# A change to a kernel

A Trainium2 kernel in Tile. Each change is traced through the code before it is run; then its result is given, and at the end why.

## The inputs

From the reference program:

~~~python
D_MODEL = 1024
BATCH = 1
SEQ = 512
DEPTH = 1
HEAD_DIM = 64
A_HEADS = 6
A_BRANCHES = ((128, 1), (512, 4), (2048, 16))
B_HEADS = 4
B_KEY_DIM = 32
B_VAL_DIM = 64
B_GATE_RANK = 16
B_GATE_TAU = 16.0
B_CHUNK = 16
C_HEADS = 6
C_BLOCK = 256
C_TOPK = 3
C_QCHUNK = 16
REL_BUCKETS = 32
REL_MAX_DIST = 2048
D_FF = 4 * D_MODEL
EPS = 1e-6
NEG_INF = -1e30
A_WIDTH = A_HEADS * HEAD_DIM
B_QK = B_HEADS * B_KEY_DIM
B_WIDTH = B_HEADS * B_VAL_DIM
C_WIDTH = C_HEADS * HEAD_DIM
MIX_WIDTH = A_WIDTH + B_WIDTH + C_WIDTH
IN_SIZES = (A_WIDTH, A_WIDTH, A_WIDTH, B_QK, B_QK, B_WIDTH, B_WIDTH, B_GATE_RANK, C_WIDTH, C_WIDTH, C_WIDTH)
IN_WIDTH = sum(IN_SIZES)
kernel_name = "hybrid_dilated_gla_moba_block"
_drawn_inputs = setup_inputs
def setup_inputs(seed: int = 0) -> dict:
    key = jax.random.key(seed)
    ks = jax.random.split(key, 14)
    f32 = jnp.float32
    nrm = lambda k, shape, s: (jax.random.normal(k, shape, f32) * s)
    return {
        "x": nrm(ks[0], (BATCH, SEQ, D_MODEL), 1.0),
        "norm1_w": 1.0 + nrm(ks[1], (DEPTH, D_MODEL), 0.02),
        "w_in": nrm(ks[2], (DEPTH, D_MODEL, IN_WIDTH), D_MODEL ** -0.5),
        "gla_w_a2": nrm(ks[3], (DEPTH, B_GATE_RANK, B_QK), B_GATE_RANK ** -0.5),
        "gla_b_a": nrm(ks[4], (DEPTH, B_QK), 0.1),
        "gla_norm_w": 1.0 + nrm(ks[5], (DEPTH, B_WIDTH), 0.02),
        "w_out": nrm(ks[6], (DEPTH, MIX_WIDTH, D_MODEL), MIX_WIDTH ** -0.5),
        "norm2_w": 1.0 + nrm(ks[7], (DEPTH, D_MODEL), 0.02),
        "w_ff1": nrm(ks[8], (DEPTH, D_MODEL, D_FF), D_MODEL ** -0.5),
        "w_ff2": nrm(ks[9], (DEPTH, D_FF, D_MODEL), D_FF ** -0.5),
        "rel_bias": nrm(ks[10], (REL_BUCKETS, A_HEADS + C_HEADS), 0.2),
        "final_norm_w": 1.0 + nrm(ks[11], (D_MODEL,), 0.02),
    }
def setup_inputs(seed=0):
    import zlib
    import numpy as np
    out = dict(_drawn_inputs(seed))
    spreads = {}
    factors = {'norm1_w': 3.58,
     'gla_b_a': 4.015,
     'gla_norm_w': 8.0,
     'norm2_w': 10.307,
     'final_norm_w': 8.026,
     'rel_bias': 3.944}
    for name, (base, spread) in spreads.items():
        noise = np.random.default_rng([zlib.crc32(name.encode()), seed]).standard_normal(out[name].shape)
        drawn = base * np.exp(spread * noise) if base else spread * noise
        out[name] = __import__('jax').numpy.asarray(drawn.astype(out[name].dtype))
    for name, factor in factors.items():
        out[name] = (out[name] * factor).astype(out[name].dtype)
    return out
~~~

## The kernel

This version passes the check below. Parts that the changes do not touch are left out, as marked.

~~~python
import math
from contextlib import ExitStack
import numpy as np
import concourse.bass as bass
import concourse.tile as tile
from concourse import mybir
from concourse._compat import with_exitstack
F32 = mybir.dt.float32
F32R = mybir.dt.float32r
I32 = mybir.dt.int32
AF = mybir.ActivationFunctionType
OP = mybir.AluOpType
AX = mybir.AxisListType
S = 512
D = 1024
KT = D // 128
NT = S // 128
NB = S // 128
EPS = 1e-6
BIG = 1e30
LEVELS = (64, 32, 16, 8, 4, 2, 1)
KBS = ((2,), (1, 3), (0,))
KO = (3, 4, 0, 1, 2, 5, 6, 7)
TAU = 1.0 / 16.0
LC, LT, LW, LN, WARM = 1.0, 0.5, 1.0, 0.0, 9
SWITCH = 0.2
BIGS, SLOTS, WPAIRS = 25, 52, 5
NC = 4
O_ORDER = (0, 1, 3, 5, 2, 4, 6)
PRODUCTS = ((0, "X", True, ((0, 0),)), (1, "Y", True, ((0, 0),)), (3, "Z", True, ((1, 1),)), (5, "Z", False, ((0, 1),)),
            (2, "X", False, ((0, 1),)), (4, "X", False, ((1, 1),)), (6, "X", False, ((1, 0),)))
class Op:
    def __init__(self, eng, method, args, kw):
        self.eng, self.method, self.args, self.kw = eng, method, args, kw
        self.out = args[0]
        outs = [args[0]]
        inner = [a for a in list(args[1:]) + [v for k, v in kw.items() if k != "accum_out"] if isinstance(a, bass.AP)]
        if kw.get("accum_out") is not None:
            outs.append(kw["accum_out"])
        if method == "tensor_tensor_reduce":
            outs.append(inner.pop())
        self.outs = [o.tensor.name for o in outs]
        self.ins = [a.tensor.name for a in inner] + (self.outs if "accum_op" in kw else [])
        n = 1
        for c in args[0].shape[1:]:
# ... lines 46 to 60 left out
        elif eng == "scalar":
            few = sum(a.shape[-1] == 1 and n > 4 for a in inner) + ("accum_out" in kw)
            self.cost = 0.09 + n / 1200 + 0.093 * few
        elif eng == "vector":
# ... lines 65 to 76 left out
    def __init__(self, name):
        self.name = name
    def __getattr__(self, method):
        return lambda *args, **kw: Op(self.name, method, args, kw)
class Any:
    def __init__(self, *ops, late=None):
        self.ops = ops
        self.late = late or {}
PE, ACT, DVE, POOL, SP = (Engine(n) for n in ("tensor", "scalar", "vector", "gpsimd", "sync"))
class Plan:
    LAT = 0.12
    def __init__(self, nc, resources):
        self.nc = nc
        self.clock = dict(tensor=0.0, scalar=0.0, vector=0.0, gpsimd=0.0, sync=0.0, dge=0.0, dma=0.0)
        self.ready = {}
        self.done = {}
        self.free = {k: [0.0] * n for k, n in resources.items()}
        self.streams = []
        self.now = 0.0
        self.mode = None
    def spawn(self, gen, prio=0):
        self.streams.append(dict(gen=gen, prio=prio, item=None, at=self.now, sent=None, n=len(self.streams)))
    def fire(self, key, t=None):
        self.done[key] = self.now if t is None else t
    def give(self, res):
        self.free[res].append(self.now)
    def start(self, op, at):
        return max([self.clock[op.eng], at] + [self.ready.get(n, 0.0) for n in op.ins])
    def issue(self, op, at):
        getattr(getattr(self.nc, op.eng), op.method)(*op.args, **op.kw)
        t = self.start(op, at)
        end = t + op.cost
        if op.mode:
            end += SWITCH * (self.mode not in (None, op.mode))
            self.mode = op.mode
        self.clock[op.eng] = end
        if op.method == "dma_start":
            if "accum_op" in op.kw:
                self.clock["dma"] = max(self.clock["dma"], end + 1.0) + op.size / op.rate
                end = self.clock["dma"] + 3.0
            else:
                self.clock["dge"] = max(self.clock["dge"], t) + 0.47
                self.clock["dma"] = max(self.clock["dma"], self.clock["dge"] + 0.65) + op.size / op.rate
                end = self.clock["dma"] + 2.0
        for n in op.outs:
            self.ready[n] = max(self.ready.get(n, 0.0), end + self.LAT)
        return end
    def best(self, st):
        def end(o):
            return self.start(o, st["at"]) + o.cost + st["item"].late.get(o.eng, 0.0)
        return min(st["item"].ops, key=end) if isinstance(st["item"], Any) else st["item"]
    def run(self):
        while self.streams:
            cand, moved = None, False
            for st in list(self.streams):
                while True:
# ... lines 133 to 141 left out
                    if isinstance(it, tuple):
# ... lines 143 to 147 left out
                        elif kind == "wait":
                            if key not in self.done:
                                break
                            st["at"] = max(st["at"], self.done[key])
                        else:
                            if not self.free[key]:
                                break
                            t = min(self.free[key])
# ... lines 156 to 165 left out
            if cand is None:
                if moved:
                    continue
                if self.streams:
                    raise RuntimeError("streams wait for ever")
                return
            t, _, _, st, o = cand
            end = 0.0
            for x in o if isinstance(o, list) else [o]:
                end = max(end, self.issue(x, t))
            st["item"], st["sent"] = None, end
@with_exitstack
def hybrid_block_kernel(ctx: ExitStack, tc: tile.TileContext, xT_d, x_d, w0_d, wv_d, wqk_d, wo_d, w1_d, w2_d,
                        nw_d, ba_d, wa2_d, gw_d, fw_d, rb_d, oh_d, cst_d, lm_d, out_d):
    nc = tc.nc
    consts = ctx.enter_context(tc.tile_pool(name="consts", bufs=1))
    wp = ctx.enter_context(tc.tile_pool(name="wp", bufs=BIGS))
    sp = ctx.enter_context(tc.tile_pool(name="sp", bufs=1))
    dr = ctx.enter_context(tc.tile_pool(name="dr", bufs=1, space=bass.MemoryType.DRAM))
    ps = ctx.enter_context(tc.tile_pool(name="ps", bufs=2, space=bass.MemoryType.PSUM))
    ctx.enter_context(tc.manual_schedule())
    BANKS = dict(mm=2, s=2, pt=2, o=1, g=1)
    plan = Plan(nc, dict(BANKS, raw=3, rawv=5, rawo=8, w=WPAIRS, big=BIGS, raw2=3, part=5, lev=4, xp=2))
    spawn, fire, give = plan.spawn, plan.fire, plan.give
    late = dict(copy=LC, tt=LT)
    def slot(name, dt=F32, shape=(128, 512)):
        return sp.tile(list(shape), dt, name=name, tag="slot", bufs=SLOTS)
    def big(name, dt=F32, shape=(128, 1024)):
        return wp.tile(list(shape), dt, name=name, tag="big", bufs=BIGS)
    def small(name, shape):
        return sp.tile(list(shape), F32, name=name, tag="small_" + "_".join(map(str, shape)), bufs=16 if shape[1] <= 2 else 3)
    def bank(tag, name):
        return ps.tile([128, 512], F32, name=name, tag=tag, bufs=BANKS[tag])
    def f32(ap):
        return ap.bitcast(F32)
    def copy(out, src):
        return Any(ACT.activation(out, src, AF.Copy), DVE.tensor_copy(out, src), late=dict(vector=late["copy"]))
    def tt(out, a, b, op, dve=None):
        return Any(DVE.tensor_tensor(out, a, b, op=op), POOL.tensor_tensor(out, a, b, op=op),
                   late=dict(vector=late["tt"] if dve is None else dve))
    nw = consts.tile([128, 2, KT], F32)
    nw2 = consts.tile([128, KT], F32)
    nnw = consts.tile([128, KT], F32)
    hsel = consts.tile([128, 4], F32)
    bav = consts.tile([128, 1], F32)
    ones = consts.tile([128, 128], F32)
    eps = consts.tile([128, 1], F32)
    rstd = consts.tile([128, NT], F32)
    nrstd = consts.tile([128, NT], F32)
    cst, smask, misc = slot("cst"), slot("smask"), slot("misc")
    ident, flip, bmask = cst[:, 0:128], cst[:, 128:256], cst[:, 256:512]
    rb, wa2, gw = misc[:, 0:128], misc[:, 128:256], misc[:, 256:512]
    lmask = slot("lmask", I32, (128, len(LEVELS), 64))
    oneh = [slot("oneh", shape=(128, 320)) for _ in range(2)]
    alT = slot("alT", shape=(128, 512))
    xT = [slot("xT") for _ in range(KT)]
    tab = dr.tile([12, 640], F32, name="tab")
    R, Rn8, ssx = slot("R"), slot("Rn8"), slot("ssx")
    xh = [slot("xh", F32R) for _ in range(KT)]
    xl = [slot("xl", F32R) for _ in range(KT)]
    w0 = []
    pieces = []
    loaded = {}
    VB = {}
    raws = {}
    def piece(key, src, n=1024):
        pieces.append((key, src, n))
    def fetch():
        for key, src, n in pieces:
            if key[0] == "x":
                yield SP.dma_start(xT[key[1]], src)
                fire(("x", key[1]))
                continue
            if key[0] == "x3":
                x3[key[1:]] = slot("x3")
                yield SP.dma_start(x3[key[1:]], src)
                continue
            if key == "o":
                yield from fetch_o()
                continue
            if key == "v":
                yield from fetch_v()
                continue
            yield ("take", "raw")
            yield ("take", "big")
            raw = raws[key] = big("wraw")
            yield SP.dma_start(raw[:, :n], src)
            fire(("raw", key))
    def parts(key, src, n=1024):
        yield ("take", "w")
        yield ("take", "big")
        yield ("take", "big")
        hi = big("wh", F32R)
        lo = big("wl", F32R)
        loaded[key] = (hi, lo)
        if key[0] == units[0]:
            for c in (slice(0, 512), slice(512, 1024)):
                yield ACT.activation(hi[:, c], src[:, c], AF.Copy)
            for c in (slice(0, 512), slice(512, 1024)):
                yield DVE.tensor_tensor(lo[:, c], src[:, c], f32(hi[:, c]), op=OP.subtract)
            fire(("w", key))
            return
        if key == ("0", 0):
            for c in (slice(0, 272), slice(272, n)):
                yield DVE.tensor_copy(hi[:, c], src[:, c])
        else:
            yield ACT.activation(hi[:, :n], src[:, :n], AF.Copy)
        fire(("wh", key))
        yield DVE.tensor_tensor(lo[:, :n], src[:, :n], f32(hi[:, :n]), op=OP.subtract)
        fire(("w", key))
    def give_w():
        give("w")
        give("big")
        give("big")
    def cut():
        for key, src, n in pieces:
            if key[0] in ("x", "x3"):
                continue
            if key == "v":
                yield from cut_v()
                yield ("prio", 3)
                continue
            if key == "o":
                yield from cut_o()
                continue
            yield ("wait", ("raw", key))
            yield from parts(key, raws.pop(key), n)
            give("raw")
            give("big")
    def v_plus(n, ip, t, q):
        yield POOL.dma_start(t, wv_d[q[1], 2 * q[0] + ip], accum_op=OP.add)
        VB[n, ip] = t
        fire(("vB", n, ip))
    def fetch_v():
        for n, q, more in ((0, (0, 0), None), (1, (1, 0), None), (3, (0, 0), (0, 1)), (5, (1, 1), None), (4, (0, 1), (1, 1))):
            for ip in range(2):
                yield ("take", "rawv")
                yield ("take", "big")
                VB[n, ip] = t = big("wraw")
                yield SP.dma_start(t, wv_d[q[1], 2 * q[0] + ip])
                if more:
                    spawn(v_plus(n, ip, t, more), 3)
                else:
                    fire(("vB", n, ip))
    def cut_v():
        for n, *_ in PRODUCTS:
            if n == 2:
                yield ("prio", 0.8)
            for ip in range(2):
                yield ("wait", ("vB", n, ip))
                t = VB[n, ip]
                yield from parts(("v", n, ip), t)
                if n in (3, 2):
                    spawn(v_plus(*((2, ip, t, (1, 1)) if n == 3 else (6, ip, t, (1, 0)))), 3)
# ... lines 320 to 322 left out
    def x_sums():
        def block(t, m):
            return t[:, m * 256:(m + 1) * 256]
        def parts_of(n, src, scaled=True):
            yield ("take", "xp")
# ... lines 328 to 339 left out
            fire(("xs", n))
        yield ("wait", ("xl", 7))
        yield ("take", "big")
        s = big("xs")
# ... lines 344 to 362 left out
    def o_plus(n, ip, t, qs):
        for q in qs:
            yield POOL.dma_start(t, wo_d[q[0], q[1], ip], accum_op=OP.add)
        VB["o", n, ip] = t
        fire(("oB", n, ip))
    def fetch_x3():
        for t in range(NT):
            if t % 2 == 0:
                yield ("wait", ("qk", 4 + t // 2))
            for half in range(2):
                x3[t, half] = slot("x3")
                yield SP.dma_start(x3[t, half], x_d[t * 128:(t + 1) * 128, half * 512:half * 512 + 512])
                fire(("x3", t, half))
    def fetch_o():
        for n, q, more in ((0, (0, 0), None), (1, (1, 0), None), (5, (1, 1), None), (4, (0, 1), ((1, 1),))):
            for ip in range(2):
                yield ("take", "rawo")
                yield ("take", "big")
                VB["o", n, ip] = t = big("wraw")
                yield SP.dma_start(t, wo_d[q[0], q[1], ip])
                if more:
                    spawn(o_plus(n, ip, t, more), 3)
                else:
                    fire(("oB", n, ip))
    def cut_o():
        for n in O_ORDER:
            if n == 6:
                yield ("prio", 0.4)
            for ip in range(2):
                yield ("wait", ("oB", n, ip))
                t = VB["o", n, ip]
                yield from parts(("o", n, ip), t)
                if n in (0, 3, 2):
                    m, q = {0: (3, (0, 1)), 3: (2, (1, 1)), 2: (6, (1, 0))}[n]
                    spawn(o_plus(m, ip, t, (q,)), 3)
                else:
                    give("rawo")
                    give("big")
            fire(("o cut", n))
    XS = {}
    units = [(i, c) for c in range(NC) for i in (1, 2)]
    quads = {}
    B = {}
    def quad_d(u, q, ip):
        return (w1_d if u[0] == 1 else w2_d)[u[1], q[0], q[1], ip]
# ... lines 408 to 422 left out
    def give_raw():
        give("big")
        give("raw2")
    def sums_ff(u, ip):
        def plus(t, q):
            yield POOL.dma_start(t, quad_d(u, q, ip), accum_op=OP.add)
        def add(a, b):
            yield DVE.tensor_tensor(a, a, b, op=OP.add)
        def made(n, t):
            B[u, n, ip] = t
            fire(("B", u, n, ip))
        def done(n):
            yield ("wait", ("cut", u, n, ip))
        def loaded_(n):
            yield ("wait", ("quad", u, n, ip))
            return quads[u, n, ip]
# ... lines 439 to 454 left out
        else:
# ... lines 456 to 477 left out
            else:
                yield from done(5)
                yield from plus(b22, (0, 1))
                made(4, b22)
        yield from done(2)
        yield from plus(t, (1, 0))
        made(6, t)
# ... lines 485 to 487 left out
    def give_after(u, n, ip):
        def stream():
            yield ("wait", ("cut", u, n, ip))
            give_raw()
        spawn(stream(), 0)
    def fewer():
        for _ in range(2):
            yield ("take", "w")
    def cut_ff():
        for u in units:
            for o, (n, *_) in enumerate(PRODUCTS):
# ... lines 499 to 506 left out
                    yield ("prio", 1.5 + o)
                for ip in range(2):
                    yield ("wait", ("B", u, n, ip))
                    yield from parts((u, n, ip), B[u, n, ip])
                    fire(("cut", u, n, ip))
                    if n in (1, 4, 6):
                        give_raw()
    def scaled_x(k):
        yield ("wait", ("x", k))
        for c in (slice(0, 256), slice(256, 512)) if k == 0 else (slice(0, 512),):
            yield ACT.activation(xh[k][:, c], xT[k][:, c], AF.Copy, scale=nw[:, 0, k:k + 1])
        fire(("xh", k))
        if k == 0:
            yield ("wait", ("wh", ("0", 0)))
        yield DVE.scalar_tensor_tensor(xl[k], xT[k], nw[:, 0, k:k + 1], f32(xh[k]), op0=OP.mult, op1=OP.subtract)
        fire(("xl", k))
        sq = ssx if k == 0 else slot("sq")
        if k:
            yield ("wait", ("ssx", k - 1))
        yield ACT.activation(sq, xT[k], AF.Square)
        if k:
            yield DVE.tensor_tensor(ssx, ssx, sq, op=OP.add)
        fire(("ssx", k))
    def newton(y, m, t):
        yield DVE.tensor_tensor(t, y, y, op=OP.mult)
        yield DVE.scalar_tensor_tensor(t, t, -0.5, m, op0=OP.mult, op1=OP.mult)
        yield DVE.scalar_tensor_tensor(y, t, 1.5, y, op0=OP.add, op1=OP.mult)
    def rsqrt(y, m, t):
        yield ACT.activation(y, m, AF.Ln)
        yield ACT.activation(y, y, AF.Exp, scale=-0.5)
        yield from newton(y, m, t)
    def load_small():
        yield ("wait", ("xh", 1))
        for t, d in ((cst, cst_d[:, 0:512]), (smask, cst_d[:, 512:1024]), (hsel, cst_d[:, 1024:1028]), (rb[:34, :12], rb_d),
                     (bav, ba_d), (wa2[:16], wa2_d)):
            yield POOL.dma_start(t, d)
        for i in range(2):
            yield POOL.dma_start(oneh[i][:34], oh_d[:, i * 320:(i + 1) * 320])
        fire("consts")
        spawn(bias_table(oneh), 1)
        yield POOL.dma_start(lmask, lm_d)
        yield POOL.dma_start(gw, bass.AP(tensor=gw_d.tensor, offset=gw_d.offset, ap=[[0, 128], [1, 256]]))
    def row_scale():
        yield ("wait", "first6")
# ... lines 551 to 554 left out
        yield [PE.matmul(rsp[:, 2 * t:2 * t + 2], ssx[:, t * 128:(t + 1) * 128], ones[:, :2], start=True, stop=True)
               for t in range(NT)]
        ss = small("ss", (128, NT))
        yield DVE.tensor_scalar(ss[:, :, None], rsp[:, :2 * NT].rearrange("p (t c) -> p t c", c=2)[:, :, :1], 1.0 / D, EPS,
                                op0=OP.mult, op1=OP.add)
        give("mm")
        yield ("wait", "consts")
        tmp = small("tmp4", (128, NT))
        yield from rsqrt(rstd, ss, tmp)
        yield DVE.tensor_scalar(nrstd, rstd, -1.0, None, op0=OP.mult)
# ... lines 565 to 570 left out
        yield PE.matmul(rps, ones, diag, start=True, stop=True)
# ... lines 572 to 577 left out
    def bias_table(oneh):
        yield ("wait", "R")
        for i in range(2):
            yield ("take", "s")
            vt = bank("s", "vt")
            yield PE.matmul(vt[:, :320], rb, oneh[i], start=True, stop=True)
            vals = slot("vals", shape=(12, 320))
            yield DVE.tensor_copy(vals, vt[:12, :320])
            give("s")
            yield POOL.dma_start(tab[:, i * 320:(i + 1) * 320], vals)
        fire("tab")
    vB = [slot(f"vB{i}", shape=(128, 2, 256)) for i in range(2)]
    vS = {}
    st = {}
    G = {}
    gated = [0, 0]
    mf, mh, ml = [None] * 4, [None] * 4, [None] * 4
    MS = {}
    def mix_out(k, src, res):
        i = KO.index(k)
        m = i % 4
        lo_, hi_ = src[:, :256], src[:, 256:]
        def parts_of(n, s):
            hi, lo = (x[m] for x in MS[n])
            yield ACT.activation(hi, s, AF.Copy)
            yield DVE.tensor_tensor(lo, s, f32(hi), op=OP.subtract)
            fire(("m", n, m))
        def blocks(n):
            if n in (2, 3):
                MS[n] = []
                for _ in range(2):
                    yield ("take", "big")
                    t = big("ms", F32R)
                    MS[n].append([t[:, j * 256:(j + 1) * 256] for j in range(4)])
            elif n not in MS:
                MS[n] = [[t[:, j] for t in [slot("ms", F32R, (128, 2, 256)) for _ in range(2)] for j in range(2)] for _ in range(2)]
        if i < 4:
            mf[m] = slot("mf")
            yield ACT.activation(mf[m], src, AF.Copy)
            give(res)
            fire(("mf", m))
            yield from blocks(0)
            yield from parts_of(0, mf[m][:, :256])
            yield ("prio", 2)
            yield ("wait", "late mix")
            yield from blocks(4)
            s = slot("md")[:, :256]
            yield DVE.tensor_tensor(s, mf[m][:, :256], mf[m][:, 256:], op=OP.subtract)
            yield from parts_of(4, s)
            return
        mh[m] = slot("mh", F32R)
        ml[m] = slot("ml", F32R)
        yield ACT.activation(mh[m], src, AF.Copy)
        fire(("m", 1, m))
        yield DVE.tensor_tensor(ml[m], src, f32(mh[m]), op=OP.subtract)
        fire(("m", 6, m))
        yield ("wait", ("mf", m))
        if m == 0:
            for n in (3, 2):
                yield from blocks(n)
            fire("late mix")
        else:
            yield ("wait", "late mix")
        yield from blocks(5)
        if m < 3:
            yield ("prio", 2)
        t = slot("md", shape=(128, 2, 256))
        s, f = t[:, 0], t[:, 1]
        yield DVE.tensor_tensor(s, mf[m][:, 256:], hi_, op=OP.subtract)
        yield from parts_of(3, s)
        yield DVE.tensor_tensor(s, s, mf[m][:, :256], op=OP.subtract)
        yield DVE.tensor_tensor(f, s, lo_, op=OP.add)
        give(res)
        yield from parts_of(5, f)
        yield from parts_of(2, s)
# ... lines 653 to 657 left out
    def first():
        for k in range(KT):
            yield ("wait", ("xh", k))
            yield ("wait", ("wh", ("0", k)))
            wh, wl = loaded.pop(("0", k))
            for i, (xx, ww) in enumerate(((xh[k], wh), (xl[k], wh), (xh[k], wl))):
                if i:
                    yield ("wait", (("xl", k), ("w", ("0", k)))[i - 1])
                kw = dict(start=(k == 0 and i == 0), stop=(k == KT - 1 and i == 2))
                yield ([PE.matmul(acc_v[t][:, :272], xx[:, t * 128:(t + 1) * 128], ww[:, :272], **kw) for t in range(NT)]
# ... lines 668 to 672 left out
    def gla():
# ... lines 674 to 689 left out
        yield PE.matmul(zps, wa2, alT, start=True, stop=True)
        ab = slot("ab")
        la = slot("la")
        yield ACT.activation(ab, zps, AF.Abs, bias=bav)
        yield DVE.tensor_scalar(la, zps, bav, 0.0, op0=OP.add, op1=OP.min)
# ... lines 695 to 697 left out
        yield DVE.tensor_tensor(kB, acc_k, R, op=OP.mult)
# ... lines 699 to 702 left out
        yield ACT.activation(ab, ab, AF.Exp, scale=-1.0)
        yield ACT.activation(ab, ab, AF.Ln, bias=1.0)
        yield DVE.tensor_tensor(la, la, ab, op=OP.subtract)
        b = slot("b")
        yield DVE.tensor_tensor_scan(b, smask, la, 0.0, op0=OP.mult, op1=OP.add)
# ... lines 708 to 712 left out
        for h in range(4):
            yield POOL.memset(attn[h], 0.0)
        for l0 in range(0, len(LEVELS), 2):
            pair = list(enumerate(LEVELS))[l0:l0 + 2]
# ... lines 717 to 723 left out
            for i, (li, L) in enumerate(pair):
                kq = lev.pop(li)
                for n in range(NB):
                    for h in range(4):
# ... lines 728 to 730 left out
                                             c.rearrange("p (m l) -> p m l", l=2 * L)[:, :, L:], start=True, stop=True))
            yield ops
            for i, (li, L) in enumerate(pair):
                give("lev")
                m = 64 // L
                mk = lmask[:, li, :].rearrange("p (m l) -> p m l", l=L)[:, None, :, :].to_broadcast([128, NB, m, L])
                for h, r in enumerate(("s", "s", "pt", "pt")):
                    o4 = attn[h].rearrange("p n (m l) -> p n m l", l=2 * L)[:, :, :, L:]
                    src = lp[h][:, i * 256:i * 256 + 256].rearrange("p (n m l) -> p n m l", n=NB, l=L)
                    if L >= 32:
                        for j in range(m):
                            rows = slice(2 * L * j, 2 * L * j + L)
                            yield ACT.activation(o4[rows, :, j], src[rows, :, j], AF.Copy)
                    else:
                        yield DVE.copy_predicated(o4, mk, src)
                    if li == pair[-1][0]:
                        give(r)
        fire("attn")
        yield ("wait", "carry")
# ... lines 750 to 769 left out
        for i in range(2):
# ... lines 771 to 773 left out
            yield ACT.activation(sq, of, AF.Square)
            m8, y8, t8 = (small(x, (128, 8)) for x in ("m8", "y8", "t8"))
            yield DVE.tensor_reduce(m8, sq.rearrange("p (g v) -> p g v", v=64), axis=AX.X, op=OP.add)
            yield DVE.tensor_scalar(m8, m8, 1.0 / 64.0, EPS, op0=OP.mult, op1=OP.add)
            yield from rsqrt(y8, m8, t8)
# ... lines 779 to 788 left out
        for li, L in enumerate(LEVELS):
# ... lines 790 to 807 left out
        yield ACT.activation(ek, ek, AF.Exp, scale=TAU)
        yield DVE.tensor_tensor(ek, kB, ek, op=OP.mult)
# ... lines 810 to 812 left out
        yield ACT.activation(eq, b, AF.Exp, scale=TAU)
        yield DVE.tensor_tensor(eq, qB, eq, op=OP.mult)
        qk = slot("qk")
        yield DVE.tensor_tensor(qk, qB, kB, op=OP.mult)
# ... lines 817 to 850 left out
    def attention():
        yield ("wait", "tab")
        yield ("wait", "attn")
        for p in range(6):
# ... lines 855 to 860 left out
            P = []
# ... lines 862 to 901 left out
    def turn(P, kbs, key):
        for qb in range(min(kbs), NB):
            yield ("wait", (*key, qb))
        yield ("take", "pt")
        pt = bank("pt", "ptp")
# ... lines 907 to 909 left out
        for kb in kbs:
            off[kb] = n
            for qb in range(kb, NB):
                ops.append(PE.transpose(pt[:, n:n + 128], P[qb][:, kb * 128:(kb + 1) * 128], flip))
                n += 128
        yield ops
# ... lines 916 to 920 left out
    def values():
        for ps_ in ((0, 1), (2, 3), (4,), (5,)):
# ... lines 923 to 932 left out
            for p, po in zip(ps_, pos):
                for kbs in KBS:
                    th = [st.pop(("th", p, e, kbs))[0] for e in range(2)]
                    n = 0
                    for kb in kbs:
                        w_ = slice(n, n + 512 - 128 * kb)
                        n = w_.stop
                        for e in range(2):
                            rows = slice(64 * e, 64 * e + 64)
                            v = vS[p // 3, kb][:, p % 3 * 128 + 64 * e:p % 3 * 128 + 64 * e + 64]
                            ops.append(PE.matmul(po[rows, 128 * kb:], v, th[e][:, w_], start=(kb == 2), stop=(kb == 0),
                                                 skip_group_check=True))
            yield ops
            for p, po, r in zip(ps_, pos, "og"):
                spawn(mix_out(p if p < 3 else p + 2, po, r), 1)
    def softmax(P, s, nb, key, last):
        mn, z, rz = (small(x, (128, 1)) for x in ("mn", "z", "rz"))
        yield DVE.tensor_tensor_reduce(P, s, nb, 1.0, 3e38, OP.add, OP.min, mn)
        if last:
            give(last)
        yield ACT.activation(P, P, AF.Exp, bias=mn, scale=-1.0, accum_out=z)
        yield DVE.reciprocal(rz, z)
        yield Any(DVE.tensor_scalar(P, P, rz, None, op0=OP.mult), ACT.activation(P, P, AF.Copy, scale=rz),
                  late=dict(vector=LN))
        fire(key)
    def turned(pt, n, off, kbs, key):
        th = slot("th")
        yield Any(ACT.activation(th[:, :n], pt[:, :n], AF.Copy), DVE.tensor_copy(th[:, :n], pt[:, :n]),
                  late=dict(vector=late["copy"]))
        give("pt")
        st["th", *key, kbs] = (th, off)
        fire(("th", *key, kbs))
    def dense(acc, w, ah, al, first, last, ks=range(8), cols=slice(0, 512), k0=0):
        wh, wl = w
        ks = list(ks)
        for i, k in enumerate(ks):
            w_ = slice((k0 + i) * 128, (k0 + i + 1) * 128)
            yield [PE.matmul(acc, ww[:, w_], xx[:, cols], start=(first and i + j == 0),
                             stop=(last and i == len(ks) - 1 and j == 2))
                   for j, (ww, xx) in enumerate(((wh, ah[k]), (wh, al[k]), (wl, ah[k])))]
    def v_out(n, q, acc):
        b_, targets = next((p[1], p[3]) for p in PRODUCTS if p[0] == n)
        blk, g = targets[0]
        t = 2 * blk + q
        if (g, t) not in vS:
            v = vS[g, t] = slot("v")
            yield ACT.activation(v, acc, AF.Copy, scale=rstd[:, t:t + 1])
            done = n == 6
        else:
            v = vS[g, t]
            yield DVE.scalar_tensor_tensor(v, acc, (nrstd if g else rstd)[:, t:t + 1], v, op0=OP.mult, op1=OP.add)
            done = True
        if n == 6:
            give("mm")
# ... lines 987 to 1051 left out
        st[p] = [(q2[:, 0], q2[:, 1])]
# ... lines 1053 to 1055 left out
    def k_out(p, acc):
        tk = slot("tk")
        yield DVE.tensor_tensor(tk, acc, R, op=OP.mult)
        give("mm")
        yield ("take", "big")
        k2 = big("k2", F32R, (128, 2, 512))
        yield copy(k2[:, 0], tk)
        yield DVE.tensor_tensor(k2[:, 1], tk, f32(k2[:, 0]), op=OP.subtract)
        yield ("wait", ("q", p))
        st[p].append((k2[:, 0], k2[:, 1]))
        fire(("qk", p))
    def qk_proj(p):
        for i, out in enumerate((q_out, k_out)):
            yield ("wait", ("w", ("qk", p, i)))
            yield ("take", "mm")
            acc = bank("mm", "qkps")
            yield from dense(acc, loaded.pop(("qk", p, i)), xh, xl, True, True)
            give_w()
            spawn(out(p, acc), 0.5)
    gates = []
    def gate(i):
        sg, rg = gates[i]
        y, d = (slot(x, shape=(128, 2, 256)) for x in ("y", "d"))
        yield ACT.activation(sg, sg, AF.Exp)
        yield ACT.activation(y, sg, AF.Ln, bias=1.0)
        yield ACT.activation(y, y, AF.Exp, scale=-1.0)
        yield DVE.scalar_tensor_tensor(d, sg, 1.0, y, op0=OP.add, op1=OP.mult)
        yield DVE.scalar_tensor_tensor(d, d, -2.0, y, op0=OP.add, op1=OP.mult)
        yield DVE.tensor_tensor(rg, d, rg, op=OP.mult)
        G[i] = rg.rearrange("p t c -> p (t c)")
        if len(G) == 2:
            fire("G")
    x3 = {}
    yf, Y = {}, {}
    def new(name, dt=F32):
        return slot(name, dt, (128, 2, 256))
    ssq = {}
    def square_sum(t, half, cols=slice(0, 512), more=False):
        q = small("ssq", (128, 1))
        second = t in ssq
# ... lines 1096 to 1120 left out
        yield DVE.scalar_tensor_tensor(tmp, y, y, m, op0=OP.mult, op1=OP.mult)
        yield DVE.scalar_tensor_tensor(y, tmp, -3.0, y, op0=OP.add, op1=OP.mult)
        st["inv", t] = y
    def x2_done(t, half):
        second = t in ssq
        yield from square_sum(t, half)
        if second:
            yield from inv_rms(t)
            y = st.pop(("inv", t))
            for hf in range(2):
                spawn(y_out(t, hf, y), 0.3)
    def o_add(n, q, acc):
        blk, half = next(p[3][0] for p in PRODUCTS if p[0] == n)
        t = 2 * blk + q
        yield ("wait", ("x3", t, half))
        yield DVE.tensor_tensor(x3[t, half], x3[t, half], acc, op=OP.subtract if n in (2, 4) else OP.add)
        if n in (1, 2, 4, 6):
            spawn(x2_done(t, half), 0.3)
        if n in (1, 5, 6):
            give({1: "s", 5: "pt", 6: "mm"}[n])
        else:
            fire(("oread", "Z" if n == 3 else "X", q))
    def y_out(t, half, y):
# ... lines 1144 to 1154 left out
        src = [pt[:, i * 128:(i + 1) * 128] for i in range(4)]
# ... lines 1156 to 1168 left out
        fire(("yf", t, half))
    def split(hi, lo, src):
        yield ACT.activation(hi, src, AF.Copy)
        yield DVE.tensor_tensor(lo, src, f32(hi), op=OP.subtract)
    def subtract(a, b, c):
        yield DVE.tensor_tensor(a, b, c, op=OP.subtract)
    def y_parts():
# ... lines 1176 to 1273 left out
    A = {}
    FIRST = dict(X=("s", "s"), Y=("pt", "pt"), Z=("mm", "mm"))
    TAGS = {1: dict(X=("mm", "mm"), Y=("pt", "pt"), Z=("s", "s")), 2: dict(X=("o", "g"), Y=("pt", "pt"), Z=("s", "s"))}
# ... lines 1277 to 1305 left out
        yield Any(ACT.activation(h, h, AF.Square), DVE.tensor_tensor(h, h, h, op=OP.mult), late=dict(vector=1.0))
# ... lines 1307 to 1309 left out
        def quad(j, tok):
            out = []
            for ip in range(2):
                yield ("wait", ("h", c, j, tok, ip))
                out.append(hq.pop((c, j, tok, ip)))
            return out
        def parts_of(n, src):
            for ip in range(2):
                yield ("take", "part")
                hi, lo = new("Ah", F32R), new("Al", F32R)
                yield from split(hi, lo, src[ip])
                A[c, n, ip] = (hi, lo)
                fire(("A", c, n, ip))
        def urgent(o):
            if c == NC - 1:
                yield ("prio", 1.4 + o)
# ... lines 1326 to 1350 left out
    def last_add(q, acc, cols, end):
        t = 2 + q
        yield DVE.tensor_tensor(x3[t, 0][:, cols], x3[t, 0][:, cols], acc[:, cols], op=OP.add)
        if end is None:
            fire("begun")
            return
        spawn(square_sum(t, 0, cols, not end), -1)
        if end:
            spawn(final(t, 0), -1)
            fire("last x")
# ... lines 1361 to 1376 left out
    def weighted(t, half):
        yield ("wait", "fw")
        if t < 2:
            fire(("xw", t))
            return
        yield ("wait", ("w", ((2, NC - 1), 6, 1)))
        st["xw", t] = xw = slot("xw")
        yield POOL.tensor_tensor(xw, x3[t, half], fw[:, half * 512:half * 512 + 512], op=OP.mult)
        fire(("xw", t))
# ... lines 1386 to 1405 left out
        yield ACT.activation(xw, xw, AF.Copy, scale=y)
        yield (SP if t < 3 else ACT).dma_start(out_d[ts, b], xw)
    fw = None
    def load_fw():
        nonlocal fw
        yield ("wait", ("cut", (2, NC - 1), 1, 1))
        yield ("take", "big")
        fw = big("fw")
        yield SP.dma_start(fw, bass.AP(tensor=fw_d.tensor, offset=fw_d.offset, ap=[[0, 128], [1, 1024]]))
        yield ACT.activation(fw, fw, AF.Copy, scale=-0.5)
        fire("fw")
    def ffn():
        def unit(u):
# ... lines 1419 to 1423 left out
            for o, (n, b_, first_, _) in enumerate(PRODUCTS):
                for q in range(2):
# ... lines 1426 to 1459 left out
                    if halves:
# ... lines 1461 to 1463 left out
                        for cols in (slice(0, 256), slice(256, 512)):
# ... lines 1465 to 1467 left out
                            for ip in range(2):
                                ah, al = A[c, n, ip]
                                wh, wl = loaded[u, n, ip]
                                yield [PE.matmul(to[:, cols], aa[:, i, ts], ww[:, i * 512 + cols.start:i * 512 + cols.stop],
                                                 start=(not cols.start and ip + i + j == 0), stop=(ip + i == 2 and j == 2),
                                                 skip_group_check=True)
                                       for i in range(2) for j, (aa, ww) in enumerate(((ah, wh), (al, wh), (ah, wl)))]
                            spawn(last_add(q, to, cols, cols.start > 0), -1)
                    elif layer == 1:
# ... lines 1477 to 1484 left out
    def main():
        yield from first()
        for p in range(2):
            yield from qk_proj(p)
        yield from v_proj()
        for p in range(2, 6):
            yield from qk_proj(p)
        yield from out_proj()
        yield from ffn()
    for k in range(KT):
        piece(("0", k), w0_d[k], 528)
        if k < KT - 1:
            piece(("x", k + 1), xT_d[k + 1])
    for p in range(2):
        for i in range(2):
            piece(("qk", p, i), wqk_d[2 * p + i])
    piece("v", None)
    for p in range(2, 6):
        for i in range(2):
            piece(("qk", p, i), wqk_d[2 * p + i])
    piece("o", None)
    def start():
        yield ACT.dma_start(nw, nw_d)
        yield SP.dma_start(xT[0], xT_d[0])
        fire(("x", 0))
        nc.scalar.preload_act_table_set("natural_log_exp_and_others")
        plan.clock["scalar"] += 1.3
        yield DVE.memset(ones, 1.0)
        yield DVE.memset(eps, EPS)
        for z in (rb, wa2, *oneh, alT):
            yield POOL.memset(z, 0.0)
        yield DVE.tensor_scalar(nw2, nw[:, 1], -0.5, None, op0=OP.mult)
        yield DVE.tensor_scalar(nnw, nw[:, 0], -1.0, None, op0=OP.mult)
        yield ("take", "mm")
        warm = bank("mm", "warm")
        for _ in range(WARM):
            yield PE.matmul(warm[:, :128], ones, ones, start=True, stop=True)
        give("mm")
    spawn(start(), 0)
    spawn(row_scale(), 0.5)
    spawn(load_small(), 3)
    spawn(load_fw(), 3)
# ... lines 1527 to 1535 left out
    spawn(values(), 0)
    plan.run()
def _bucket(n):
    n = np.maximum(n, 0)
    logv = np.log(np.maximum(n, 1).astype(np.float32) / 16).astype(np.float32) / np.float32(math.log(2048 / 16))
    large = np.minimum(16 + (logv * np.float32(16)).astype(np.int32), 31)
    return np.where(n < 16, n, large)
def _constants():
    d = 511 - np.arange(640)
# ... lines 1545 to 1560 left out
    for li, L in enumerate(LEVELS):
        i = np.array([x for x in range(128) if x // L % 2 == 1])
        j = np.arange(128)
        lm[:, li, :] = (j[:, None] // L % 2 == 0) & (j[:, None] // (2 * L) == i[None, :] // (2 * L))
    return oh, ind, cst, lm
def kernel(x, norm1_w, w_in, gla_w_a2, gla_b_a, gla_norm_w, w_out, norm2_w, w_ff1, w_ff2, rel_bias, final_norm_w):
    import concourse.bacc as _bacc
# ... lines 1568 to 1573 left out
    aq, ak, av, bq, bk, bv, br, ba, cq, ck, cv = np.split(
        wi, [384, 768, 1152, 1280, 1408, 1664, 1920, 1936, 2320, 2704], axis=1)
    def kt(w):
        return w.reshape(w.shape[0] // 128, 128, w.shape[1])
    w0 = kt(np.concatenate([bv, ba, bq, bk], axis=1))
    wv = np.stack([kt(np.concatenate([v, br[:, i * 128:(i + 1) * 128]], axis=1)).reshape(4, 2, 128, 512)
                   .transpose(0, 2, 1, 3).reshape(4, 128, 1024) for i, v in enumerate((av, cv))])
    def cols(w):
        m = w.shape[1] // 128
        return w.reshape(-1, 128, m, 128).transpose(2, 1, 0, 3)
    q_ = np.concatenate([cols(aq), cols(cq)])
    k_ = np.concatenate([cols(ak), cols(ck)])
    wqk = np.stack([q_, k_], axis=1).reshape(12, 128, 1024)
    wo = w_out[0].reshape(8, 128, 1024)[list(KO)].reshape(2, 2, 2, 128, 2, 512).transpose(0, 4, 1, 3, 2, 5).reshape(2, 2, 2, 128, 1024)
    w1 = w_ff1[0].reshape(2, 2, 2, 128, NC, 2, 512).transpose(4, 0, 5, 1, 3, 2, 6).reshape(NC, 2, 2, 2, 128, 1024)
    w2 = w_ff2[0].reshape(NC, 2, 2, 2, 128, 2, 512).transpose(0, 1, 5, 2, 4, 3, 6).reshape(NC, 2, 2, 2, 128, 1024)
    nw = np.stack([n.reshape(8, 128).T for n in (norm1_w, norm2_w)], axis=1)
    ins = dict(xT=x[0].T.reshape(8, 128, 512), x=x[0], w0=w0, wv=wv, wqk=wqk, wo=wo, w1=w1, w2=w2, nw=nw,
               ba=gla_b_a.reshape(128, 1), wa2=gla_w_a2[0], gw=gla_norm_w.reshape(1, 256), fw=final_norm_w.reshape(1, 1024),
               rb=np.concatenate([rel_bias, ind]), oh=oh, cst=cst, lm=lm)
    nc = _bacc.Bacc("TRN2", target_bir_lowering=False, num_devices=1)
    arrays, args = {}, []
    for name, arr in ins.items():
        arr = np.ascontiguousarray(arr)
        arrays[f"in_{name}"] = arr
        args.append(nc.dram_tensor(f"in_{name}", arr.shape, mybir.dt.from_np(arr.dtype), kind="ExternalInput").ap())
    args.append(nc.dram_tensor("out_0", (512, 1024), F32, kind="ExternalOutput").ap())
    with tile.TileContext(nc) as tc:
        hybrid_block_kernel(tc, *args)
    r = _run(nc, [arrays], core_ids=[0])
    return np.ascontiguousarray(r.results[0]["out_0"]).reshape(1, 512, 1024)
~~~

## The check

Each version is built for the chip and then run in the instruction-level simulator with its race detector on. The run must end, and the outputs must be finite and agree with the reference within bounds. A version can fail by a data race, a semaphore race, a deadlock, NaN or inf, wrong values, a read of memory that it has not written, or a refusal by the build. The simulator fills memory that was never written with NaN and refuses most reads of bytes that still belong to an earlier tile. Tile gives a tile its slot at its first write; tiles of one tag take their slots in the order in which the code first writes them, while other ready work may be reordered; a deadlock over slots is found when the kernel is built. The race detector takes semaphore waits and drains, with what follows from them, as order. Queue order serves between TensorE's matmuls and transposes, except in the row-tile case below; on another engine it does not order a compute instruction's write after an earlier compute instruction's read, whatever the distance. It also counts as data races, when nothing orders them, two engines on one PSUM bank and 32-partition quadrant, reads included; two matmuls from different row tiles of one tiling mode into one bank and quadrant; and two Pool instructions in which different Q7 cores both read or both write the same 16 partitions, the cores being counted from each operand's start partition. A wait on an engine's compute instruction covers its earlier compute instructions. Most reads of SBUF or PSUM bytes last written under another tensor's name are refused, padding included.

## Change 1, to the kernel above

~~~diff
--- before.py
+++ after.py
@@ -22,7 +22,7 @@
 KBS = ((2,), (1, 3), (0,))
 KO = (3, 4, 0, 1, 2, 5, 6, 7)
 TAU = 1.0 / 16.0
-LC, LT, LW, LN, WARM = 1.0, 0.5, 1.0, 0.0, 9
+LC, LT, LW, LN, WARM = 1.0, 0.5, 1.0, 0.0, 6
 SWITCH = 0.2
 BIGS, SLOTS, WPAIRS = 25, 52, 5
 NC = 4
@@ -175,8 +175,8 @@
                 end = max(end, self.issue(x, t))
             st["item"], st["sent"] = None, end
 @with_exitstack
-def hybrid_block_kernel(ctx: ExitStack, tc: tile.TileContext, xT_d, x_d, w0_d, wv_d, wqk_d, wo_d, w1_d, w2_d,
-                        nw_d, ba_d, wa2_d, gw_d, fw_d, rb_d, oh_d, cst_d, lm_d, out_d):
+def hybrid_block_kernel(ctx: ExitStack, tc: tile.TileContext, xT_d, x_d, w0n_d, w0_d, wv_d, wqk_d, wo_d, w1_d, w2_d,
+                        ba_d, wa2_d, gw_d, fw_d, rb_d, oh_d, cst_d, lm_d, out_d):
     nc = tc.nc
     consts = ctx.enter_context(tc.tile_pool(name="consts", bufs=1))
     wp = ctx.enter_context(tc.tile_pool(name="wp", bufs=BIGS))
@@ -249,7 +249,11 @@
             yield ("take", "raw")
             yield ("take", "big")
             raw = raws[key] = big("wraw")
-            yield SP.dma_start(raw[:, :n], src)
+            if key == ("0", 0):
+                yield ACT.dma_start(raw[:, :288], w0n_d)
+                yield ACT.dma_start(raw[:, 288:544], w0_d[0][:, 272:528])
+            else:
+                yield SP.dma_start(raw[:, :n], src)
             fire(("raw", key))
     def parts(key, src, n=1024):
         yield ("take", "w")
@@ -266,8 +270,14 @@
             fire(("w", key))
             return
         if key == ("0", 0):
-            for c in (slice(0, 272), slice(272, n)):
-                yield DVE.tensor_copy(hi[:, c], src[:, c])
+            halves = (slice(0, 272), slice(0, 272)), (slice(272, 528), slice(288, 544))
+            for c, s in halves:
+                yield DVE.tensor_copy(hi[:, c], src[:, s])
+            fire(("wh", key))
+            for c, s in halves:
+                yield DVE.tensor_tensor(lo[:, c], src[:, s], f32(hi[:, c]), op=OP.subtract)
+            fire(("w", key))
+            return
         else:
             yield ACT.activation(hi[:, :n], src[:, :n], AF.Copy)
         fire(("wh", key))
@@ -289,7 +299,14 @@
                 yield from cut_o()
                 continue
             yield ("wait", ("raw", key))
-            yield from parts(key, raws.pop(key), n)
+            raw = raws.pop(key)
+            if key == ("0", 0):
+                yield DVE.tensor_copy(nw, raw[:, 272:288].rearrange("p (c k) -> p c k", c=2))
+                fire("nw")
+            yield from parts(key, raw, n)
+            if key == ("0", 0):
+                yield DVE.tensor_scalar(nw2, nw[:, 1], -0.5, None, op0=OP.mult)
+                yield DVE.tensor_scalar(nnw, nw[:, 0], -1.0, None, op0=OP.mult)
             give("raw")
             give("big")
     def v_plus(n, ip, t, q):
@@ -513,12 +530,14 @@
                         give_raw()
     def scaled_x(k):
         yield ("wait", ("x", k))
+        yield ("wait", "nw")
         for c in (slice(0, 256), slice(256, 512)) if k == 0 else (slice(0, 512),):
             yield ACT.activation(xh[k][:, c], xT[k][:, c], AF.Copy, scale=nw[:, 0, k:k + 1])
         fire(("xh", k))
         if k == 0:
             yield ("wait", ("wh", ("0", 0)))
-        yield DVE.scalar_tensor_tensor(xl[k], xT[k], nw[:, 0, k:k + 1], f32(xh[k]), op0=OP.mult, op1=OP.subtract)
+        for c in (slice(0, 256), slice(256, 512)) if k == 0 else (slice(0, 512),):
+            yield DVE.scalar_tensor_tensor(xl[k][:, c], xT[k][:, c], nw[:, 0, k:k + 1], f32(xh[k][:, c]), op0=OP.mult, op1=OP.subtract)
         fire(("xl", k))
         sq = ssx if k == 0 else slot("sq")
         if k:
@@ -536,7 +555,8 @@
         yield ACT.activation(y, y, AF.Exp, scale=-0.5)
         yield from newton(y, m, t)
     def load_small():
-        yield ("wait", ("xh", 1))
+        yield ("wait", ("xh", 2))
+        yield POOL.tensor_copy(misc[:1, 255:256], xh[2][:1, :1].bitcast(F32))
         for t, d in ((cst, cst_d[:, 0:512]), (smask, cst_d[:, 512:1024]), (hsel, cst_d[:, 1024:1028]), (rb[:34, :12], rb_d),
                      (bav, ba_d), (wa2[:16], wa2_d)):
             yield POOL.dma_start(t, d)
@@ -737,7 +757,7 @@
                 for h, r in enumerate(("s", "s", "pt", "pt")):
                     o4 = attn[h].rearrange("p n (m l) -> p n m l", l=2 * L)[:, :, :, L:]
                     src = lp[h][:, i * 256:i * 256 + 256].rearrange("p (n m l) -> p n m l", n=NB, l=L)
-                    if L >= 32:
+                    if L >= 16:
                         for j in range(m):
                             rows = slice(2 * L * j, 2 * L * j + L)
                             yield ACT.activation(o4[rows, :, j], src[rows, :, j], AF.Copy)
@@ -946,12 +966,24 @@
             for p, po, r in zip(ps_, pos, "og"):
                 spawn(mix_out(p if p < 3 else p + 2, po, r), 1)
     def softmax(P, s, nb, key, last):
-        mn, z, rz = (small(x, (128, 1)) for x in ("mn", "z", "rz"))
+        mn = small("mn", (128, 1))
+        p, side, qb = key
+        if ("z", p, qb) not in st:
+            st["z", p, qb] = small("z", (128, 2)), small("rz", (128, 2))
+        z, rz = st["z", p, qb]
         yield DVE.tensor_tensor_reduce(P, s, nb, 1.0, 3e38, OP.add, OP.min, mn)
         if last:
             give(last)
-        yield ACT.activation(P, P, AF.Exp, bias=mn, scale=-1.0, accum_out=z)
-        yield DVE.reciprocal(rz, z)
+        yield ACT.activation(P, P, AF.Exp, bias=mn, scale=-1.0, accum_out=z[:, side:side + 1])
+        fire(("z", *key))
+        yield ("wait", ("z", p, 1 - side, qb))
+        if ("z", p, qb) in st:
+            st.pop(("z", p, qb))
+            yield DVE.reciprocal(rz, z)
+            fire(("rz", p, qb))
+        else:
+            yield ("wait", ("rz", p, qb))
+        rz = rz[:, side:side + 1]
         yield Any(DVE.tensor_scalar(P, P, rz, None, op0=OP.mult), ACT.activation(P, P, AF.Copy, scale=rz),
                   late=dict(vector=LN))
         fire(key)
@@ -1504,8 +1536,9 @@
             piece(("qk", p, i), wqk_d[2 * p + i])
     piece("o", None)
     def start():
-        yield ACT.dma_start(nw, nw_d)
-        yield SP.dma_start(xT[0], xT_d[0])
+        plan.clock["dge"] = -0.6
+        for i in range(2):
+            yield SP.dma_start(xT[0][:, i * 256:i * 256 + 256], xT_d[0][:, i * 256:i * 256 + 256])
         fire(("x", 0))
         nc.scalar.preload_act_table_set("natural_log_exp_and_others")
         plan.clock["scalar"] += 1.3
@@ -1513,8 +1546,6 @@
         yield DVE.memset(eps, EPS)
         for z in (rb, wa2, *oneh, alT):
             yield POOL.memset(z, 0.0)
-        yield DVE.tensor_scalar(nw2, nw[:, 1], -0.5, None, op0=OP.mult)
-        yield DVE.tensor_scalar(nnw, nw[:, 0], -1.0, None, op0=OP.mult)
         yield ("take", "mm")
         warm = bank("mm", "warm")
         for _ in range(WARM):
@@ -1588,7 +1619,7 @@
     w1 = w_ff1[0].reshape(2, 2, 2, 128, NC, 2, 512).transpose(4, 0, 5, 1, 3, 2, 6).reshape(NC, 2, 2, 2, 128, 1024)
     w2 = w_ff2[0].reshape(NC, 2, 2, 2, 128, 2, 512).transpose(0, 1, 5, 2, 4, 3, 6).reshape(NC, 2, 2, 2, 128, 1024)
     nw = np.stack([n.reshape(8, 128).T for n in (norm1_w, norm2_w)], axis=1)
-    ins = dict(xT=x[0].T.reshape(8, 128, 512), x=x[0], w0=w0, wv=wv, wqk=wqk, wo=wo, w1=w1, w2=w2, nw=nw,
+    ins = dict(xT=x[0].T.reshape(8, 128, 512), x=x[0], w0n=np.concatenate([w0[0][:, :272], nw.reshape(128, 16)], axis=1), w0=w0, wv=wv, wqk=wqk, wo=wo, w1=w1, w2=w2,
                ba=gla_b_a.reshape(128, 1), wa2=gla_w_a2[0], gw=gla_norm_w.reshape(1, 256), fw=final_norm_w.reshape(1, 1024),
                rb=np.concatenate([rel_bias, ind]), oh=oh, cst=cst, lm=lm)
     nc = _bacc.Bacc("TRN2", target_bir_lowering=False, num_devices=1)
~~~

### Trace

1. The hunks, in order.
   - `WARM` 9 to 6: fewer warm matmuls into the `mm` bank.
   - Signature and `ins`: `w0n_d` added after `x_d`, `nw_d` removed.
   - `fetch`: piece `("0", 0)` becomes two ACT DMAs into columns 0:288 and 288:544 of a `big` tile.
   - `parts` and `cut`: new source offsets for `hi` and `lo`; `nw`, `nw2` and `nnw` are written here.
   - `scaled_x`: waits for `"nw"`, and `xl[0]` is written in halves.
   - `load_small`: waits for `("xh", 2)`, then a Pool copy into `misc[:1, 255:256]`.
   - Levels: `L >= 16` goes to ACT.
   - `softmax`: `z` and `rz` become [128,2] tiles shared by two sides, tag `small_128_2`, with new events.
   - `start`: `xT[0]` loads in halves, `dge` clock is -0.6, and the `nw` load and the `nw2`/`nnw` ops leave.

2. Do arguments and shapes line up? `ins` runs xT, x, w0n, w0, wv, wqk, wo, w1, w2, ba, wa2, gw, fw, rb, oh, cst, lm, and the signature has the same order. `w0` joins bv 256, ba 16, bq 128 and bk 128, giving 528 columns. `w0n` is 272 + 16 = 288 wide. Host `nw` is (128, 2, 8), so its flat column is 8c + k. The read `raw[:, 272:288].rearrange("p (c k) -> p c k", c=2)` restores it exactly.

3. Are the moved weights right? `raw[:, 288:544]` holds `w0_d[0][:, 272:528]`. The pairs are `(slice(0, 272), slice(0, 272))` and `(slice(272, 528), slice(288, 544))`, both with equal widths of 272 and 256. `hi` columns 0 to 527 are written before `fire(("wh", key))`, `lo` columns 0 to 527 before `fire(("w", key))`, and the `return` skips the old body. Columns 544:1024 of the raw tile are not read. Other keys take the unchanged ACT branch and the unchanged subtraction.

4. Who writes `nw` before its readers? `cut` waits for `("raw", ("0", 0))`, copies, then fires `"nw"`; `scaled_x` waits for it before its first use. `fetch` fires the raw event only after both ACT DMAs have been issued, and a Tile dependency covers their completion. Neither `fetch` nor this first part of `cut` waits for `xh`, so no cycle forms: x0 and raw 0 are independent.

5. Can `nnw` or `nw2` be read before it is issued? Both follow the `lo` ops in `cut`, ahead of `give("raw")`. A reader such as `x_sums` begins with `("wait", ("xl", 7))`. That needs `("x", 7)`, queued behind raw piece `("0", 6)`. With `raw=3`, that piece's take needs earlier gives, the first of which follows the `nnw` op. Part of `x_sums` is left out, but its opening wait closes this for anything past it. The `nw2` users belong to the normalised y, far later.

6. `scaled_x(0)`: `xh[0]` columns 0:256 and 256:512 are written, then `xl[0]` in the same two slices, and together they cover 512. The source `xT[0]` comes from two SP DMAs for `i` = 0 and 1, columns 0:256 and 256:512, with `fire(("x", 0))` after both. Names and dtypes match the whole-tile form. The -0.6 on the `dge` clock enters only `max(self.clock["dge"], t)`, an estimate.

7. Does the Pool copy damage `wa2`? Column 255 of `misc` is column 127 of `wa2`, row 0. The later `(wa2[:16], wa2_d)` DMA writes rows 0 to 15 over all 128 columns, so the value is replaced before `PE.matmul(zps, wa2, alT, ...)`. The read of `xh[2][:1, :1]` comes after `("xh", 2)`, in SBUF, with `bitcast(F32)`. The copy and the preceding memset both start at partition 0, so partition 0 belongs to one Q7 core in each. Write-after-write among memset, copy and DMA overlaps on one tile, for which Tile makes waits. `xh[2]` needs x2 and `nw`, neither of which needs `load_small`.

8. Levels at L = 16: m = 4 and rows are 0:16, 32:48, 64:80 and 96:112, so start partitions are 0, 32, 64 and 96. `o4[rows, :, j]` and `src[rows, :, j]` are both [16, 4, 16]. `_constants` is partly left out, but the printed mask is `(j // L % 2 == 0) & (j // (2L) == i // (2L))`. For column block j at 32j+16 it selects rows 32j to 32j+15, the same rows. Everything else stays at the Pool memset's zero, as with the predicated copy. L = 8 stays on DVE and shares the bank with L = 16. The Trainium skill's PSUM page makes two engines on one bank and quadrant a collision, reads included; Tile serialises same-bank accesses of two engines, and `give(r)` comes after the L = 8 read.

9. `softmax`, one pair by hand. Side 0 of (p, qb) creates `z` and `rz`; side 1 finds them in `st`. Each Exp writes its column `z[:, side:side + 1]`, then fires `("z", p, side, qb)`. The first side past the wait for the other pops the entry and issues `DVE.reciprocal(rz, z)` with both columns issued. The second finds it missing and waits for `("rz", p, qb)`. Could side 1 arrive after the pop and create a second tile? The pop needs `("z", p, 1, qb)`, fired only after side 1 took its references. Values per column are unchanged. Operands are 4-byte aligned fp32 and the pointer scalar is [P,1].

10. Key form: `turn` waits for `(*key, qb)` and `values` pops `("th", p, e, kbs)` while `turned` stores `("th", *key, kbs)`. So the softmax key is (p, e, qb) and the unpacking fits.

11. Does the mutual wait deadlock? The bank is returned by `give(last)` before the new wait, so a waiting side holds no `s` bank. What it holds is its P slot. The calls in `attention` are left out. If they are spawned, side 1 proceeds; if side 0 were run inline, or its turn awaited before side 1, the plan would raise. `turn` waiting on fired events suggests separate streams, though the printed lines do not settle it.

12. Small-tile pressure: `small_128_2` has 16 buffers, two per (p, qb), so eight pairs fit, or 16 softmaxes. Before, three [128,1] tiles per softmax over 16 buffers allowed about five. With qb = 0..3 and both sides, one p needs 8 buffers. Holding side 0's P longer also raises demand on the 52 slots, and that peak cannot be formed from the printed lines.

13. Space: 52 × 2048 = 106496 and 25 × 4096 = 102400, in all 208896 of about 212,800 bytes. Constants padded to 32 bytes come to 512 + 64 + 7 × 32 = 800. Smalls: 512 for width 1, 512 for width 2, 96 each for widths 4 and 8. The printed sum is 210912, leaving about 1,900 bytes. The width-2 tag adds at most 512. Other small shapes in left-out lines are not counted.

14. Warm matmuls: six into a bank never read, given back afterwards. The removed DVE ops in `start` had no event attached. The table preload still precedes the first activation, which now waits for two DMAs.

15. Weighing: no fault is certain on the printed lines. The riskiest new access is the two-column `reciprocal` read of `z`, closed by `("wait", ("z", p, 1 - side, qb))`. The leading residual risk is a planner or slot deadlock from paired softmaxes in the left-out part of `attention`, then space. The forecast is that the version passes.

Verdict before the run: it passes the check (chance of passing: 80 in 100).

### Result

The version passed the check.

## Why change 1 passed

A near version read memory that it had not written, or went out of bounds:

~~~text
RuntimeError: Attempt to read data for sbuf tensor rz_1119 (id: 206) accessed memory that's uninitialized
~~~

From that version to this one:

~~~diff
--- before.py
+++ after.py
@@ -978,7 +978,10 @@
         fire(("z", *key))
         yield ("wait", ("z", p, 1 - side, qb))
-        if ("rz", p, qb) not in plan.done:
+        if ("z", p, qb) in st:
+            st.pop(("z", p, qb))
+            yield DVE.reciprocal(rz, z)
             fire(("rz", p, qb))
-            yield DVE.reciprocal(rz, z)
+        else:
+            yield ("wait", ("rz", p, qb))
         rz = rz[:, side:side + 1]
         yield Any(DVE.tensor_scalar(P, P, rz, None, op0=OP.mult), ACT.activation(P, P, AF.Copy, scale=rz),
~~~

The easiest break is the paired softmax. One `DVE.reciprocal(rz, z)` now serves two sides that run as the planner picks, and each side then reads its own column of `rz`. Tile orders a read after a write only if the write is issued first, so the multiply must not be issued ahead of the reciprocal.

The near version fired `("rz", p, qb)` before it yielded the reciprocal. The other side then found the key in `plan.done`, skipped the branch without a wait, and could issue its multiply by `rz` first. The message fits this: `rz_1119` was read while uninitialized. It does not name the reading instruction, but in `softmax` the multiply, on DVE or ACT, is the only reader of `rz`.

In this version `st.pop(("z", p, qb))` elects one side. That side yields the reciprocal and only then fires the event, and the other takes `yield ("wait", ("rz", p, qb))`. Both columns of `z` are issued first, because each side fires `("z", *key)` after its Exp and waits for its partner's. The partner already holds the tiles when the entry is popped. The rule comes from the planner code and the message. The passing run shows that the pairing does not deadlock.

On a chip. No chip run of this version is shown, and a pass in the simulator leaves that open.

The trace in hindsight. The forecast was right. Step 9 decided it: it traced the pop, the reciprocal and the wait for `("rz", p, qb)`, and it asked about a late partner. The sum in step 13 recounts to 210912 bytes with about 1,900 left. Step 11 rested on left-out lines of `attention` and a guess at separate streams. Step 12 left the peak of the 52 slots open, and step 13 left other small shapes uncounted. The result settles all three doubts: the plan ends, no slot deadlock arises, and the tiles fit.

To carry over. When two generator streams come to share one computed tile, check that the event for it is fired after the producing instruction is issued, and that the stream which does not produce it waits for that event before its read.
